# A change to a kernel

A Trainium2 kernel in raw Bass. Each change is traced through the code before it is run; then its result is given, and at the end why.

## The inputs

From the reference program:

~~~python
D_MODEL = 1024
BATCH = 1
SEQ = 256
DEPTH = 2
DEC_BATCH = 8
DEC_SEQ = 1
PAST_LEN = 1024
PAGE_SIZE = 128
N_EVEN = (DEPTH + 1) // 2
N_ODD = DEPTH // 2
MIX_WIDTH = D_MODEL
CONV_CH = MIX_WIDTH // 2
CONV_GROUPS = 8
CONV_W = 3
SGU_CH = MIX_WIDTH // 2
SGU_GROUPS = 4
SGU_GROUP_CH = SGU_CH // SGU_GROUPS
CHUNK = 128
N_HEADS = 16
HEAD_DIM = MIX_WIDTH // N_HEADS
N_KV_HEADS = 4
GROUP = N_HEADS // N_KV_HEADS
ROPE_DIM = HEAD_DIM // 4
ROPE_THETA = 500000.0
IDX_HEADS = 8
IDX_DIM = 64
IDX_ROPE_DIM = IDX_DIM // 4
TOPK_MAX = 256
Q_BLOCK = 64
D_FF = 256 * ((8 * D_MODEL // 3 + 255) // 256)
N_EXPERTS = 8
TOP_K = 2
D_EXPERT = D_MODEL
ALPHA = (2 * DEPTH) ** 0.25
BETA = (8 * DEPTH) ** -0.25
LN_EPS = 1e-5
EVEN_IN = 3 * CONV_CH + 2 * SGU_CH
EVEN_SPLITS = [CONV_CH, 2 * CONV_CH, 3 * CONV_CH, 3 * CONV_CH + SGU_CH]
Q_END = N_HEADS * HEAD_DIM
K_END = Q_END + N_KV_HEADS * HEAD_DIM
V_END = K_END + N_KV_HEADS * HEAD_DIM
QI_END = V_END + IDX_HEADS * IDX_DIM
~~~

The reference program's inputs, by name, type and shape:

~~~text
x_prompt: float32 [1, 256, 1024]
x_sample: float32 [8, 1, 1024]
cache_k: float32 [1, 80, 128, 4, 64]
cache_v: float32 [1, 80, 128, 4, 64]
cache_kidx: float32 [1, 80, 128, 64]
state_conv: float32 [1, 8, 2, 512]
page_table: int32 [8, 8]
ln1_g: float32 [2, 1024]
ln1_b: float32 [2, 1024]
ln2_g: float32 [2, 1024]
ln2_b: float32 [2, 1024]
w_in_even: float32 [1, 1024, 2560]
conv_w: float32 [1, 3, 512]
sgu_ln_g: float32 [1, 512]
sgu_ln_b: float32 [1, 512]
sgu_w: float32 [1, 4, 128, 128]
sgu_b: float32 [1, 4, 128]
w_out_even: float32 [1, 1024, 1024]
ffn_w1: float32 [1, 1024, 2816]
ffn_w3: float32 [1, 1024, 2816]
ffn_w2: float32 [1, 2816, 1024]
w_in_odd: float32 [1, 1024, 2120]
w_out_odd: float32 [1, 1024, 1024]
router_w: float32 [1, 1024, 8]
router_b: float32 [1, 8]
moe_w1: float32 [1, 8, 1024, 1024]
moe_w3: float32 [1, 8, 1024, 1024]
moe_w2: float32 [1, 8, 1024, 1024]
~~~

## The kernel

This version passes the check below. Parts that the changes do not touch are left out, as marked.

~~~python
from contextlib import ExitStack
import numpy as np
import concourse.bass as bass
from concourse import mybir
F32 = mybir.dt.float32
I32 = mybir.dt.int32
U32 = mybir.dt.uint32
ALU = mybir.AluOpType
ACT = mybir.ActivationFunctionType
AX = mybir.AxisListType.X
P = 128
D = 1024
KD = D // P
TP, TS = 256, 8
T = TP + TS
CH = 512
# ... lines 17 to 22 stand in the diff
RUN = 8
TOPK_P, TOPK_S = 64, 256
ALPHA = 4.0 ** 0.25
# ... lines 26 to 28 left out
NSLOT = 6
NB = 4
V_LN1G, V_LN1B, V_LN2G, V_LN2B, V_SG, V_SB, V_CW, NVEC = 0, 16, 32, 48, 64, 68, 72, 84
QI, KI, KK, VV, QQ = 0, 4, 5, 7, 9
ROPED = [QI, QI + 1, QI + 2, QI + 3, KI, KK, KK + 1] + [QQ + c for c in range(KD)]
class Count:
    def __init__(self, sem):
        self.sem, self.base, self.k, self.phase = sem, 0, 0, 0
    def inc(self, ins, by=1):
        ins.then_inc(self.sem, by)
        self.k += by
        return self.base + self.k
    def enter(self, i, per):
        self.start, self.per = self.base + self.k, per
        self.base, self.k, self.phase = self.start + i * per, 0, self.start
    def leave(self, n):
        assert self.k == self.per, (self.k, self.per)
        self.base, self.k = 0, self.start + n * self.per
        self.phase = 0
# ... lines 48 to 54 stand in the diff
        ctx.enter_context(nc.allow_non_contiguous_dma(reason="small tables and packed vectors"))
        def sb(name, shape, dt=F32):
            return ctx.enter_context(nc.sbuf_tensor(name, shape, dt))
        def sem(name):
            return ctx.enter_context(nc.semaphore(name))
        slot = [sb(f"slot{i}", [P, 4096]) for i in range(NSLOT)]
        xT = sb("xT", [P, KD, T])
        rT = sb("rT", [P, KD, T])
        sqT = sb("sqT", [P, KD, T])
# ... lines 64 to 72 stand in the diff
        one8 = sb("one8", [8, P])
        vecraw = sb("vecraw", [NVEC, P])
        vec = sb("vec", [P, NVEC])
# ... lines 76 to 78 left out
        silu = sb("silu", [P, 2, T])
        eps = sb("eps", [P, 1])
# ... lines 81 to 87 left out
        kvs = sb("kvs", [8, 512])
        kit = sb("kit", [P, 3, 64])
        wit = sb("wit", [P, 2, 8])
# ... lines 91 to 104 stand in the diff
        zext = scr[:, 0:4 * 258].rearrange("p (c t) -> p c t", c=4)
        vtok = scr[:, 1040:2064].rearrange("p (t c) -> p t c", t=2)
        wsT = scr[:, 3072:3584].rearrange("p (g i) -> p g i", g=4)
# ... lines 108 to 119 left out
        S = [scr[:, 2048 + 1024 * i:3072 + 1024 * i].rearrange("p (u h s) -> p u h s", u=2, h=2) for i in range(2)]
# ... lines 121 to 130 left out
        lgS = scr[:, 0:1152]
        SS = scr[:, 3072:3072 + 1032]
        bSS = scr[:, 4112:4112 + 1032]
# ... lines 134 to 142 stand in the diff
        slab_in = [sem(f"slab_in{s}") for s in range(NSLOT)]
        pool_consts, causal_w = sem("pool_consts"), sem("causal_w")
        group_done = sem("group_done")
# ... lines 146 to 152 stand in the diff
        z_done, z_t, z_copied = sem("z_done"), sem("z_t"), sem("z_copied")
        rot_done, roped = sem("rot_done"), sem("roped")
        tok_t, tok_copied = sem("tok_t"), sem("tok_copied")
        dots_done, rel_done, rel_used = sem("dots_done"), sem("rel_done"), sem("rel_used")
        sc_causal, bias_done, bias_causal = sem("sc_causal"), sem("bias_done"), sem("bias_causal")
        lg_done, lg_read, exp_done, prob_done = sem("lg_done"), sem("lg_read"), sem("exp_done"), sem("prob_done")
# ... lines 159 to 163 left out
        wib_in, wib_done, sdots, srel_done = sem("wib_in"), sem("wib_done"), sem("sdots"), sem("srel_done")
        score_done, new_masked, row_t, row_done = sem("score_done"), sem("new_masked"), sem("row_t"), sem("row_done")
        row_masked, mask_wide, mask_copied = sem("row_masked"), sem("mask_wide"), sem("mask_copied")
        k_in = [sem(f"k_in{i}") for i in range(2)]
        v_in = [sem(f"v_in{i}") for i in range(2)]
        qbd_done, k_t, k_copied = sem("qbd_done"), sem("k_t"), sem("k_copied")
# ... lines 170 to 182 stand in the diff
        EIN_ORDER = (4, 1, 2, 3, 0)
        G_EIN = KD
        G_MIX = G_EIN + 20
        G_EOUT = G_MIX + 4
        G_UP = G_EOUT + KD
# ... lines 188 to 196 stand in the diff
            return v[:, 0], v[:, 1]
        @block.sync
        def _(sp):
            last = [None] * NSLOT
# ... lines 201 to 218 left out
            before = [last[s] for s in S_UP]
# ... lines 220 to 232 left out
            before = [last[s] for s in S_DOWN]
# ... lines 234 to 262 left out
            def load_expert(s, e):
                if s < 4:
                    for v, w in zip(up_views(s), (moe_w1[0], moe_w3[0])):
                        src = w[bass.ds(e, 1), :, 256 * s:256 * s + 256]
                        load(s, v, src.rearrange("e (k p) n -> p (e k) n", p=P))
                else:
                    src = moe_w2[0][bass.ds(e, 1), :, 512 * (s - 4):512 * (s - 4) + 512]
                    load(s, slab(s, KD, 512), src.rearrange("e (k p) n -> p (e k) n", p=P))
# ... lines 271 to 279 left out
            sp.dma_start(kv(k_p), ktv[:, :, 0:256]).then_inc(kv_stored, 16)
            sp.dma_start(kv(v_p), ktv[:, :, 256:512]).then_inc(kv_stored, 16)
            sp.dma_start(ki_p[0, 0].rearrange("(t p) d -> p t d", p=P), kit[:, 0:2, :]).then_inc(kv_stored, 16)
            sp.dma_start(k_s[0, :, 0].rearrange("b h d -> b (h d)"), kvs[:, 0:256]).then_inc(kv_stored, 16)
            sp.dma_start(v_s[0, :, 0].rearrange("b h d -> b (h d)"), kvs[:, 256:512]).then_inc(kv_stored, 16)
            sp.dma_start(ki_s[0, :, 0], kit[0:8, 2, :]).then_inc(kv_stored, 16)
# ... lines 286 to 300 stand in the diff
        def _(pool):
            pool.memset(ones[:], 1.0 / D).then_inc(pool_consts, 1)
# ... lines 303 to 309 stand in the diff
                             (vecraw[16:32], ln1_b.rearrange("l (c p) -> (l c) p", p=P)),
                             (vecraw[32:48], ln2_g.rearrange("l (c p) -> (l c) p", p=P)),
                             (vecraw[48:64], ln2_b.rearrange("l (c p) -> (l c) p", p=P)),
# ... lines 313 to 332 left out
            pool.affine_select(out=wsr, in_=wsr, pattern=[[0, 4], [-1, P]], compare_op=ALU.is_ge, fill=0.0,
                               base=0, channel_multiplier=1).then_inc(causal_w, 1)
            pool.dma_start(conv_s[0, :, 0, :], str_[1:16:2, :]).then_inc(state_stored, 16)
            pool.wait_ge(idx_done, 1)
            kirows = cache_kidx[0].rearrange("n (r s) d -> (n r) (s d)", s=RUN)
            krows = cache_k[0].rearrange("n (r s) h d -> (n r) (s h d)", s=4)
# ... lines 339 to 348 stand in the diff
                pool.indirect_dma_start(out=dst, out_offset=None, in_=vrows,
                                        in_offset=off(0, b)).then_inc(v_in[b % 2], 16)
            for b in range(2):
                gather_ki(b)
            pool.wait_ge(x_ready, 4 + 2 * KD)
# ... lines 354 to 369 left out
            pool.affine_select(out=sc9, in_=sc9, pattern=[[-1, 8]], compare_op=ALU.is_equal, fill=NEG,
                               base=0, channel_multiplier=1).then_inc(new_masked, 1)
            for u in range(2, 2 * TS):
                pool.wait_ge(k_t, 2 * (u - 1))
                gather_k(u)
# ... lines 375 to 380 stand in the diff
            loads = [Count(s) for s in slab_in]
            got = [0]
            def arrived(s, by=16):
                loads[s].k += by
                pe.wait_ge(slab_in[s], loads[s].base + loads[s].k)
            def bank():
                g = done.base + done.k
                if done.phase + done.k >= NB:
                    pe.wait_ge(group_free, g - (NB - 1))
                return ps[(done.phase + done.k) % NB]
            def group(lhs, rhs, n, m=P):
                out = bank()[0:m, 0:T]
                for k in range(n):
                    mm = pe.matmul(out, lhs(k), rhs(k), start=(k == 0), stop=(k == n - 1))
                done.inc(mm)
            def stats(c, n, src, sq, ready):
                if c == 0 and got[0]:
                    pe.wait_ge(var_done, got[0])
                pe.wait_ge(*ready)
                squares[0] += 1
                pe.wait_ge(sq_done, squares[0])
                pe.matmul(ps[4][:, 0:T], ones[:], src[:, c, :], start=(c == 0), stop=(c == n - 1))
                mm = pe.matmul(ps[5][:, 0:T], ones[:], sq[:, c, :], start=(c == 0), stop=(c == n - 1))
                if c == n - 1:
                    mm.then_inc(stats_done, 1)
                    got[0] += 1
            squares = [0]
# ... lines 408 to 420 left out
            for c in range(KD):
                b = bank()
                for t in range(2):
                    pe.transpose(b[:, P * t:P * t + P], xtok[:, t, P * c:P * c + P], ident)
# ... lines 425 to 431 stand in the diff
            mm.then_inc(even_t, 1)
            for g in range(4):
                mm = pe.transpose(ps[7][:, P * g:P * g + P], wsr[:, g, :], ident)
            mm.then_inc(even_t, 1)
            pe.wait_ge(group_free, KD)
# ... lines 437 to 466 left out
            def up(s, xin):
                arrived(s, 32)
                for j in range(2):
                    for v in up_views(s):
                        group(lambda k: v[:, k, P * j:P * j + P], xin, KD)
# ... lines 472 to 533 left out
            for u in range(4):
                t, c0 = u // 2, 2 * (u % 2)
                L = P * (t + 1)
# ... lines 537 to 544 left out
            def logits(u):
                t, c0 = u // 4, 2 * (u % 4)
                L = P * (t + 1)
# ... lines 548 to 672 left out
            pe.wait_ge(x_ready, 4 + 3 * KD)
            for t in range(3):
                m = P if t < 2 else 8
                out = ps[6][0:m, 8 * t:8 * t + 8]
                for k in range(KD):
# ... lines 678 to 719 stand in the diff
            def squares(n, src, ready):
                for c in range(n):
                    act.wait_ge(ready[0], ready[1] + c + 1)
                    act.activation(sqT[:, c, :], src[:, c, :], ACT.Square).then_inc(sq_done, 1)
            def norm(n, dst, src, g, b):
                norms[0] += 1
                act.wait_ge(var_done, norms[0])
                act.activation(rstd[:], var[:], ACT.Sqrt, bias=eps[:, 0:1]).then_inc(std_done, 1)
                for c in range(n):
                    cen[0] += 1
                    act.wait_ge(centred, cen[0])
                    act.activation(dst[:, c, :], src[:, c, :], ACT.Identity, scale=vec[:, g + c:g + c + 1],
                                   bias=vec[:, b + c:b + c + 1]).then_inc(x_ready, 1)
            def silus(n, g0, first):
                for m in range(n):
                    act.wait_ge(group_done, g0 + 2 * m + 1)
                    act.wait_ge(group_free, g0 + 2 * m - 2)
                    act.activation(silu[:, m % 2, :], ps[(first + 2 * m) % NB][:, 0:T], ACT.Silu).then_inc(silu_done, 1)
# ... lines 738 to 744 stand in the diff
            with act.Fori(0, 2) as i:
                silus(10, G_UP + 20 * i, G_UP % NB)
# ... lines 747 to 752 stand in the diff
            for u in range(4):
                L = P * (u // 2 + 1)
# ... lines 755 to 761 left out
            def exps(u):
                L = P * (u // 4 + 1)
                for half in range(2):
                    act.wait_ge(lg_read, 2 * u + half + 1)
                    for c in range(2):
                        col = 4 * (u % 2) + 2 * half + c
                        row_ = S[u % 2][:, half, c, 0:L]
                        ins = act.activation(row_, row_, ACT.Exp, bias=stat[:, col:col + 1],
# ... lines 770 to 812 left out
            act.activation(SS, SS, ACT.Exp, bias=st8[:, 0:1], accum_out=st8[:, 1:2]).then_inc(sexp_done, 1)
            act.wait_ge(spt_done, 1)
            for a in range(2):
                act.copy(PTs[:, 4 * a:4 * a + 4, :].rearrange("p r q -> p (r q)"), ps[a][:, :]).then_inc(spt_copied, 1)
            act.copy(PTs[0:8, 8, :], ps[6][0:8, 0:P]).then_inc(spt_copied, 1)
            squares(KD, rT, (group_free, G_OOUT))
# ... lines 819 to 830 stand in the diff
            chain = Count(dchain)
            free = Count(group_free)
            norms = [0]
            def mark(ins):
                return chain.inc(ins)
            def link(ins):
                dve.wait_ge(dchain, chain.inc(ins))
            def filled(ahead=0):
                dve.wait_ge(group_done, free.base + free.k + 1 + ahead)
                return ps[(free.phase + free.k + ahead) % NB]
# ... lines 841 to 844 left out
            def norm(n, src):
                norms[0] += 1
                scale = float(KD // n)
                dve.wait_ge(stats_done, norms[0])
                link(V.tensor_scalar(mean[:], ps[4][:, 0:T], scale, None, ALU.mult))
                link(V.tensor_tensor(var[:], mean[:], mean[:], ALU.mult))
                V.scalar_tensor_tensor(out=var[:], in0=ps[5][:, 0:T], scalar=scale, in1=var[:],
                                       op0=ALU.mult, op1=ALU.subtract).then_inc(var_done, 1)
                dve.wait_ge(std_done, norms[0])
                link(V.reciprocal(rstd[:], rstd[:]))
                at = [mark(V.tensor_tensor(src[:, 0, :], src[:, 0, :], mean[:], ALU.subtract))]
                for c in range(n):
                    if c + 1 < n:
# ... lines 858 to 863 stand in the diff
            V.tensor_copy(vec[:], ps[6][:, 0:NVEC])
            V.tensor_copy(stT, ps[6][:, 128:192].rearrange("p (c n) -> p c n", c=4)).then_inc(even_tc, 1)
# ... lines 866 to 901 left out
            for t in range(2):
                ins = V.tensor_copy(vtok[:, t, :], ps[6 + t][:, :])
# ... lines 904 to 920 left out
            def hidden(m, dst):
                filled(1)
                b = ps[(free.phase + free.k + 1) % NB]
                free.inc(V.tensor_tensor(dst, silu[:, m % 2, :], b[:, 0:T], ALU.mult), 2)
            silus = Count(silu_done)
# ... lines 926 to 934 left out
            for m in range(2):
                silus.k += 1
                dve.wait_ge(silu_done, silus.base + silus.k)
# ... lines 938 to 943 stand in the diff
                n = ROPED[q]
                dve.wait_ge(rot_done, q + 1)
                mark(V.tensor_tensor(mean[:], hT[:, n, :], rope[:, 0, :], ALU.mult))
                link(V.tensor_tensor(var[:], ps[4 + q % 2][:, 0:T], rope[:, 1, :], ALU.mult))
                V.tensor_tensor(hT[:, n, :], mean[:], var[:], ALU.add).then_inc(roped, 1)
# ... lines 949 to 973 left out
            for u in range(4):
                t, c0 = u // 2, 2 * (u % 2)
                L = P * (t + 1)
                for half in range(2):
                    v = 2 * u + half
                    dve.wait_ge(rel_done, v + 1)
                    for c in range(2):
                        wgt = wit[:, t, 2 * (c0 + c) + half:2 * (c0 + c) + half + 1]
                        src = rel[half][:, c, 0:L]
                        if u % 2 == 0 and half == 0 and c == 0:
                            ins = V.tensor_scalar(sc[:, t, 0:L], src, wgt, None, ALU.mult)
                        else:
                            ins = V.scalar_tensor_tensor(out=sc[:, t, 0:L], in0=src, scalar=wgt, in1=sc[:, t, 0:L],
# ... lines 987 to 996 left out
            for t in range(2):
                L = P * (t + 1)
# ... lines 999 to 1002 left out
            def masked_logits(u):
                t = u // 4
                L = P * (t + 1)
# ... lines 1006 to 1018 left out
            def probs(u):
                L = P * (u // 4 + 1)
# ... lines 1021 to 1062 left out
            for a in range(2):
# ... lines 1064 to 1068 left out
                ins = V.tensor_reduce(out=score[:, a].rearrange("p r b -> p b r"),
# ... lines 1070 to 1094 left out
            dve.wait_ge(v_used, TS)
            for j in range(2):
                o = ps[4][:, 64 * j:64 * j + 64].rearrange("p (b x) -> p x b", b=8)
                V.tensor_copy(yT[lo, 4 * j:4 * j + 4, TP:T], o[lo, 0:4])
                ins = V.tensor_copy(yT[hi, 4 * j:4 * j + 4, TP:T], o[hi, 4:8])
# ... lines 1100 to 1163 stand in the diff
    rope = np.zeros((2, P, T), np.float32)
    rope[0] = 1.0
# ... lines 1166 to 1179 left out
def kernel(**inputs):
    import concourse.bacc as bacc
    from concourse.bass_utils import run_bass_kernel_spmd
    nc = bacc.Bacc("TRN2", target_bir_lowering=False, num_devices=1)
    arrays = {name: np.ascontiguousarray(inputs[name]) for name in INPUTS}
# ... lines 1185 to 1190 stand in the diff
    return tuple(got.results[0][f"out_{i}"] for i in range(len(OUTPUTS)))
~~~

## The check

Each version is built for the chip and then run in the instruction-level simulator with its race detector on. The run must end, and the outputs must be finite and agree with the reference within bounds. A version can fail by a data race, a semaphore race, a deadlock, NaN or inf, wrong values, a read of memory that it has not written, or a refusal by the build. The simulator fills memory that was never written with NaN and refuses most reads of bytes that still belong to an earlier tile.

## Change 1, to the kernel above

~~~diff
--- before.py
+++ after.py
@@ -17,6 +17,8 @@
 FF = 2816
 KF = FF // P
 NE = 8
+CAP = 112
+ROUNDS = -(-(TP + TS) // CAP)
 PAST, PAGE = 1024, 128
 NPOOL = 80
 NPG = PAST // PAGE
@@ -48,7 +50,7 @@
 def build(nc, x_prompt, x_sample, cache_k, cache_v, cache_kidx, state_conv, page_table,
           ln1_g, ln1_b, ln2_g, ln2_b, w_in_even, conv_w, sgu_ln_g, sgu_ln_b, sgu_w, sgu_b,
           w_out_even, ffn_w1, ffn_w3, ffn_w2, w_in_odd, w_out_odd, router_w, router_b,
-          moe_w1, moe_w3, moe_w2, c_square, c_rope, c_pick,
+          moe_w1, moe_w3, moe_w2, c_square, c_rope, c_pick, x_rows, r_rows,
           y_p, y_s, k_p, v_p, ki_p, conv_p, k_s, v_s, ki_s, conv_s, chunk_s):
     ctx = ExitStack()
     with ctx:
@@ -64,9 +66,10 @@
         hT = sb("hT", [P, KF, T])
         yT = sb("yT", [P, KD, T])
         scr = sb("scr", [P, 6144])
-        kbuf = [sb("kbuf", [P, 4 * 256]), hT[:, 17:21, :].rearrange("p c t -> p (c t)")[:, 0:1024]]
-        kibuf = [sb(f"kibuf{i}", [P, RUN * 64]) for i in range(2)]
-        square = sb("square", [P, 3, P])
+        cache = sb("cache", [P, 2048])
+        kbuf = [cache[:, 0:1024], hT[:, 17:21, :].rearrange("p c t -> p (c t)")[:, 0:1024]]
+        kibuf = [cache[:, 1024 + 512 * i:1536 + 512 * i] for i in range(2)]
+        square = sb("square", [P, 5, P])
         rope = sb("rope", [P, 2, T])
         pick = sb("pick", [8, P])
         ones = sb("ones", [P, P])
@@ -91,14 +94,32 @@
         wiT = sb("wiT", [8, T])
         stat = sb("stat", [P, 24])
         qiB = sb("qiB", [P, 8, 8])
-        rt = sb("rt", [P, 3, 48])
+        lgr = sb("lgr", [P, 3, 8])
+        top = sb("top", [P, 3, 8])
+        mxi = sb("mxi", [P, 3, 8], U32)
+        topi = sb("topi", [P, 3, 8])
+        gate = sb("gate", [P, 4, 3])
+        choice = sb("choice", [P, 3, 3, 8])
+        place = sb("place", [P, 3, 8])
+        tg = sb("tg", [P, 3, 8, 2])
+        rowk = sb("rowk", [P, 3, 2], I32)
+        tmp8 = sb("tmp8", [P, 3, 8])
+        tmp8b = sb("tmp8b", [P, 3, 8])
+        rowf = sb("rowf", [P, 2, 3])
+        cnt = sb("cnt", [P, 4])
+        npass = sb("npass", [1, 1], I32)
         iota8 = sb("iota8", [P, 8])
-        mxi = sb("mxi", [P, 8], U32)
+        iotac = sb("iotac", [P, ROUNDS * CAP])
+        tokg = sb("tokg", [P, ROUNDS * NE + 1, 2])
+        curi = sb("curi", [P, 1], I32)
+        curg = sb("curg", [P, 2])
+        fin = sb("fin", [P, 3, 16])
         mx8p = sb("mx8p", [P, 8])
-        one_cell = sb("one_cell", [1, 2])
         ident = square[:, 0, :]
         rot = square[:, 1, :]
         swap = square[:, 2, :]
+        before = square[:, 3, :]
+        all1 = square[:, 4, :]
         ps = [ctx.enter_context(nc.psum_tensor(f"ps{i}", [P, 512], F32)) for i in range(8)]
         xtok = scr[:, 0:2048].rearrange("p (t d) -> p t d", t=2)
         xstok = scr[0:8, 2048:3072]
@@ -134,9 +155,15 @@
         PTs = scr[:, 0:1152].rearrange("p (r q) -> p r q", r=9)
         st8 = scr[:, 5152:5168]
         mx8 = scr[0:8, 5168:5176]
-        combT = wiT
-        yacc = hT[:, KD:2 * KD, :]
-        ytile = hT[:, 0:12, 0:256]
+        flat = lambda a: a[:].rearrange("p c t -> p (c t)")
+        xrow = flat(hT)[:, 0:3072].rearrange("p (t d) -> p t d", t=3)
+        hg = flat(hT)[:, 3072:3072 + KD * CAP].rearrange("p (c s) -> p c s", c=KD)
+        xgT = flat(hT)[:, 4000:4000 + KD * CAP].rearrange("p (c s) -> p c s", c=KD)
+        xg = flat(rT)[0:CAP, 0:D]
+        orow = flat(yT)[0:CAP, 0:D]
+        sel = scr[:, 0:3 * NE * CAP].rearrange("p (t e s) -> p t e s", t=3, e=NE)
+        res = scr[:, :].rearrange("p (t k d) -> p t k d", t=3, k=2)
+        silug = silu[:].rearrange("p a t -> p (a t)")[:, 0:2 * CAP].rearrange("p (a s) -> p a s", a=2)
         def slab(s, k, n):
             return slot[s][:, 0:k * n].rearrange("p (k n) -> p k n", k=k)
         consts_in, x_in, even_in, idx_in = sem("consts_in"), sem("x_in"), sem("even_in"), sem("idx_in")
@@ -146,7 +173,7 @@
         group_free = sem("group_free")
         silu_done = sem("silu_done")
         even_t, even_tc = sem("even_t"), sem("even_tc")
-        resid_done, sq_done = sem("resid_done"), sem("sq_done")
+        sq_done = sem("sq_done")
         stats_done, var_done, std_done = sem("stats_done"), sem("var_done"), sem("std_done")
         centred, x_ready = sem("centred"), sem("x_ready")
         vt_done, vt_copied = sem("vt_done"), sem("vt_copied")
@@ -170,13 +197,17 @@
         slg_done, slg_copied, slg_t = sem("slg_done"), sem("slg_copied"), sem("slg_t")
         smax_done, sexp_done, sprob_done = sem("smax_done"), sem("sexp_done"), sem("sprob_done")
         spt_done, spt_copied, v_used, so_done = sem("spt_done"), sem("spt_copied"), sem("v_used"), sem("so_done")
-        route_in, route_done, gate_e, comb_done, comb_t, combT_done, comb_wide, comb_ready = (
-            sem("route_in"), sem("route_done"), sem("gate_e"), sem("comb_done"), sem("comb_t"),
-            sem("combT_done"), sem("comb_wide"), sem("comb_ready"))
-        yt_done, yt_copied = sem("yt_done"), sem("yt_copied")
+        route_in, route_done, gate_e = sem("route_in"), sem("route_done"), sem("gate_e")
+        xt_t, xt_copied, rows_stored = sem("xt_t"), sem("xt_copied"), sem("rows_stored")
+        chosen, counted, passes_ready = sem("chosen"), sem("counted"), sem("passes_ready")
+        sel_ready, sel_done, cur_ready = sem("sel_ready"), sem("sel_done"), sem("cur_ready")
+        xg_in, rowk_ready, gb_in = sem("xg_in"), sem("rowk_ready"), sem("gb_in")
+        res_in = [sem(f"res_in{t}") for t in range(3)]
+        zeros_ready, rows_cleared = sem("zeros_ready"), sem("rows_cleared")
+        fvar, fstd, final_ready = sem("fvar"), sem("fstd"), sem("final_ready")
         even_stored, state_stored, kv_stored, y_stored = (
             sem("even_stored"), sem("state_stored"), sem("kv_stored"), sem("y_stored"))
-        dchain = sem("dchain")
+        dchain, tchain = sem("dchain"), sem("tchain")
         block = ctx.enter_context(nc.Block())
         S_EIN, S_EOUT, S_UP, S_UPLAST = (0, 1, 2, 3, 4), (5, 0), (1, 2, 3, 4, 5), 0
         S_DOWN, S_OIN, S_OOUT = (1, 2, 3, 4), (5, 0, 1, 2, 3), (4, 5)
@@ -188,9 +219,9 @@
         G_DOWN = G_UP + 2 * KF
         G_OIN = G_DOWN + KD
         G_OOUT = G_OIN + 18
-        G_COMB = G_OOUT + KD
-        G_MOE = G_COMB + NE
-        G_EXP = 3 * KD
+        G_XG = G_OOUT + KD
+        G_MOE = G_XG + 2
+        G_EXP = KD + 2 + 2
         kdim = "(k p) n -> p k n"
         def up_views(s):
             v = slot[s][:, :].rearrange("p (w k n) -> p w k n", w=2, k=KD)
@@ -286,15 +317,18 @@
             for s in (4, 5):
                 slot_free(s, None)
                 load_expert(s, 0)
-            with sp.Fori(1, NE) as e:
+            sp.wait_ge(passes_ready, 1)
+            n = sp.value_load(npass[0:1, 0:1], min_val=NE, max_val=ROUNDS * NE)
+            with sp.Fori(1, n) as i:
                 for s in range(NSLOT):
-                    sp.wait_ge(group_done, G_MOE + (e - 1) * G_EXP + 4 * (s + 1))
-                    load_expert(s, e)
+                    sp.wait_ge(group_done, G_MOE + (i - 1) * G_EXP + (2 * (s + 1) if s < 4 else KD + 2 + s - 3))
+                    load_expert(s, i % NE)
             for t in range(3):
-                sp.wait_ge(yt_copied, 2 * (t + 1))
-                m = P if t < 2 else 8
-                dst = y_p[0, P * t:P * t + P, :] if t < 2 else y_s[:, 0, :]
-                sp.dma_start(dst.rearrange("p (c q) -> p c q", q=256), ytile[0:m, 4 * t:4 * t + 4, :]).then_inc(y_stored, 16)
+                sp.wait_ge(final_ready, t + 1)
+                if t < 2:
+                    sp.dma_start(y_p[0, P * t:P * t + P, :], res[:, t, 0, :]).then_inc(y_stored, 16)
+                else:
+                    sp.dma_start(y_s[:, 0, :], res[0:8, t, 0, :]).then_inc(y_stored, 16)
             for stored, n in ((even_stored, 3), (state_stored, 1), (kv_stored, 6), (y_stored, 3)):
                 sp.wait_ge(stored, 16 * n)
         @block.gpsimd
@@ -303,7 +337,11 @@
             pool.memset(one8[:], 1.0).then_inc(pool_consts, 1)
             pool.iota(iota8[:], pattern=[[1, 8]], base=0, channel_multiplier=0,
                       allow_small_or_imprecise_dtypes=True).then_inc(pool_consts, 1)
-            pool.memset(one_cell[:], 0.0).then_inc(pool_consts, 1)
+            pool.iota(iotac[:], pattern=[[1, ROUNDS * CAP]], base=1, channel_multiplier=0,
+                      allow_small_or_imprecise_dtypes=True).then_inc(pool_consts, 1)
+            for t in range(3):
+                pool.iota(tg[:, t, :, 0], pattern=[[0, 8]], base=P * t, channel_multiplier=1,
+                          allow_small_or_imprecise_dtypes=True).then_inc(pool_consts, 1)
             pool.memset(eps[:], EPS).then_inc(pool_consts, 1)
             n = 0
             for dst, src in ((vecraw[0:16], ln1_g.rearrange("l (c p) -> (l c) p", p=P)),
@@ -339,10 +377,10 @@
             vrows = cache_v[0].rearrange("n (r s) h d -> (n r) (s h d)", s=RUN)
             off = lambda a, b: bass.IndirectOffsetOnAxis(ap=idx[:, a, b:b + 1].bitcast(U32), axis=0)
             def gather_ki(b):
-                pool.indirect_dma_start(out=kibuf[b % 2][:], out_offset=None, in_=kirows,
+                pool.indirect_dma_start(out=kibuf[b % 2], out_offset=None, in_=kirows,
                                         in_offset=off(0, b)).then_inc(ki_in[b % 2], 16)
             def gather_k(u):
-                pool.indirect_dma_start(out=kbuf[u % 2][:], out_offset=None, in_=krows,
+                pool.indirect_dma_start(out=kbuf[u % 2], out_offset=None, in_=krows,
                                         in_offset=off(1 + u % 2, u // 2)).then_inc(k_in[u % 2], 16)
             def gather_v(b):
                 dst = (rT, sqT)[b % 2][:].rearrange("p c t -> p (c t)")[:, 0:RUN * 256]
@@ -375,6 +413,35 @@
             for b in range(2, TS):
                 pool.wait_ge(v_used, b - 1)
                 gather_v(b)
+            for a, v in enumerate((ln2_g, ln2_b)):
+                pool.dma_start(cache[:, D * a:D * a + D], v[1:2, :].to_broadcast([P, D])).then_inc(gb_in, 16)
+            pool.wait_ge(xt_copied, 6)
+            pool.dma_start(x_rows[0:TP, :].rearrange("(t p) d -> p t d", p=P), xrow[:, 0:2, :]).then_inc(rows_stored, 16)
+            pool.dma_start(x_rows[TP:T, :], xrow[0:8, 2, :]).then_inc(rows_stored, 16)
+            def gather_x(i, places):
+                pool.wait_ge(cur_ready, i + 1)
+                if places:
+                    pool.wait_ge(sel_done, places)
+                pool.indirect_dma_start(out=xg, out_offset=None, in_=x_rows,
+                                        in_offset=bass.IndirectOffsetOnAxis(ap=curi[0:CAP, 0:1].bitcast(U32), axis=0)
+                                        ).then_inc(xg_in, 16)
+            pool.wait_ge(rows_cleared, 16)
+            gather_x(0, 0)
+            pool.wait_ge(passes_ready, 1)
+            n = pool.value_load(npass[0:1, 0:1], min_val=NE, max_val=ROUNDS * NE)
+            with pool.Fori(0, n) as i:
+                pool.wait_ge(group_done, G_MOE + (i - 1) * G_EXP + KD + 2)
+                gather_x(i + 1, ROUNDS)
+                pool.wait_ge(group_free, G_MOE + (i + 1) * G_EXP)
+                pool.dma_start(r_rows[bass.ds(i * CAP, CAP), :], orow).then_inc(rows_stored, 16)
+            pool.wait_ge(rows_stored, 32 + 16 * n)
+            pool.wait_ge(rowk_ready, 1)
+            for t in range(3):
+                m = P if t < 2 else 8
+                for k in range(2):
+                    pool.indirect_dma_start(out=res[0:m, t, k, :], out_offset=None, in_=r_rows,
+                                            in_offset=bass.IndirectOffsetOnAxis(
+                                                ap=rowk[0:m, t, k:k + 1].bitcast(U32), axis=0)).then_inc(res_in[t], 16)
         @block.tensor
         def _(pe):
             done = Count(group_done)
@@ -425,7 +492,7 @@
                 done.inc(pe.transpose(b[:, TP:T], xstok[:, P * c:P * c + P], square[0:8, 0, 0:8]))
             pe.wait_ge(even_in, 16 * 12)
             pe.wait_ge(causal_w, 1)
-            pe.wait_ge(pool_consts, 5)
+            pe.wait_ge(pool_consts, 8)
             pe.transpose(ps[6][:, 0:NVEC], vecraw[:], square[0:NVEC, 0, 0:NVEC])
             for c in range(4):
                 mm = pe.transpose(ps[6][:, 128 + 16 * c:144 + 16 * c], str_[:, P * c:P * c + P], square[0:16, 0, 0:16])
@@ -678,42 +745,74 @@
                     pe.matmul(out, xT[:, k, P * t:P * t + m], wrt[:, k, :], start=(k == 0), stop=False)
                 mm = pe.matmul(out, one8[0:1, 0:m], wrb[:], start=False, stop=True)
                 mm.then_inc(route_done, 1)
-            pe.wait_ge(comb_done, 3)
-            for t in range(3):
-                m = P if t < 2 else 8
-                mm = pe.transpose(ps[7][0:8, P * t:P * t + m], rt[0:m, t, 40:48], square[0:m, 0, 0:m])
-            mm.then_inc(comb_t, 1)
-            pe.wait_ge(combT_done, 1)
-            for e in range(NE):
-                b = bank()
-                done.inc(pe.matmul(b[:, 0:T], square[0:8, 0, e:e + 1].to_broadcast([8, P]), combT[:],
-                                   start=True, stop=True))
-            with pe.Fori(0, NE) as e:
-                done.enter(e, G_EXP)
-                for s in range(NSLOT):
-                    loads[s].enter(e, 32 if s < 4 else 16)
-                    if s < 4:
-                        up(s, x)
-                    else:
-                        if s == 4:
-                            pe.wait_ge(group_free, G_MOE + e * G_EXP + 2 * KD)
-                        arrived(s)
-                        for j in range(4):
-                            group(lambda k: slab(s, KD, 512)[:, k, P * j:P * j + P], lambda k: hT[:, k, :], KD)
-                    loads[s].leave(NE)
-                done.leave(NE)
-            for c in range(KD):
-                stats(c, KD, rT, sqT, (resid_done, c + 1))
-            pe.wait_ge(x_ready, 4 + 4 * KD)
             for t in range(3):
                 m = P if t < 2 else 8
                 for a in range(2):
-                    n = 2 * t + a
-                    if n >= 2:
-                        pe.wait_ge(yt_copied, n - 1)
+                    q = 2 * t + a
+                    if q >= 2:
+                        pe.wait_ge(xt_copied, q - 1)
+                    else:
+                        pe.wait_ge(var_done, got[0])
                     for c in range(4):
-                        mm = pe.transpose(ps[6 + n % 2][0:m, P * c:P * c + P], xT[:, 4 * a + c, P * t:P * t + m], ident)
-                    mm.then_inc(yt_done, 1)
+                        mm = pe.transpose(ps[4 + q % 2][0:m, P * c:P * c + P], xT[:, 4 * a + c, P * t:P * t + m], ident)
+                    mm.then_inc(xt_t, 1)
+            pe.wait_ge(chosen, 1)
+            for t in range(4):
+                m = 8 if t == 2 else P
+                out = ps[7][0:m, 8 * t:8 * t + 8]
+                last = min(t, 2)
+                for k in range(last + 1):
+                    mk = P if k < 2 else 8
+                    w = before if k == t else all1
+                    mm = pe.matmul(out, w[0:mk, 0:m], choice[0:mk, 2, k, :], start=(k == 0), stop=(k == last))
+            mm.then_inc(counted, 1)
+            for r in range(ROUNDS):
+                for e in range(NE):
+                    out = ps[(6, 7, 6)[r]][0:CAP, 2 * e:2 * e + 2]
+                    for t in range(3):
+                        m = P if t < 2 else 8
+                        if e == 0:
+                            pe.wait_ge(sel_ready, 3 * r + t + 1)
+                        mm = pe.matmul(out, sel[0:m, t, e, :], tg[0:m, t, e, :], start=(t == 0), stop=(t == 2))
+                mm.then_inc(sel_done, 1)
+            def gathered():
+                for a in range(2):
+                    b = bank()
+                    for c in range(4):
+                        mm = pe.transpose(b[:, CAP * c:CAP * c + CAP], xg[:, P * (4 * a + c):P * (4 * a + c) + P],
+                                          square[0:CAP, 0, 0:CAP])
+                    done.inc(mm)
+            pe.wait_ge(xg_in, 16)
+            gathered()
+            pe.wait_ge(passes_ready, 1)
+            n = pe.value_load(npass[0:1, 0:1], min_val=NE, max_val=ROUNDS * NE)
+            with pe.Fori(0, n) as i:
+                done.enter(i, G_EXP)
+                for s in range(NSLOT):
+                    loads[s].enter(i, 32 if s < 4 else 16)
+                pe.wait_ge(group_free, done.base)
+                for s in range(4):
+                    arrived(s, 32)
+                    for j in range(2):
+                        b = bank()
+                        for a, v in enumerate(up_views(s)):
+                            for k in range(KD):
+                                mm = pe.matmul(b[:, CAP * a:CAP * a + CAP], v[:, k, P * j:P * j + P], xgT[:, k, :],
+                                               start=(k == 0), stop=(k == KD - 1))
+                        done.inc(mm)
+                pe.wait_ge(xg_in, 16 * (i + 2))
+                gathered()
+                pe.wait_ge(group_free, done.base + KD)
+                for s in (4, 5):
+                    arrived(s)
+                    b = bank()
+                    for k in range(KD):
+                        mm = pe.matmul(b[0:CAP, :], hg[:, k, :], slab(s, KD, 512)[:, k, :],
+                                       start=(k == 0), stop=(k == KD - 1))
+                    done.inc(mm)
+                for s in range(NSLOT):
+                    loads[s].leave(n)
+                done.leave(n)
         @block.scalar
         def _(act):
             norms, cen = [0], [0]
@@ -738,7 +837,7 @@
             vT = hT[:, 16:20, :]
             squares(4, vT, (group_free, G_EIN))
             act.wait_ge(even_tc, 2)
-            act.wait_ge(pool_consts, 5)
+            act.wait_ge(pool_consts, 8)
             norm(4, vT, vT, V_SG, V_SB)
             squares(KD, rT, (group_free, G_EOUT))
             norm(KD, xT, rT, V_LN1G, V_LN1B)
@@ -747,6 +846,11 @@
             silus(2, G_UP + 40, G_UP % NB)
             squares(KD, rT, (group_free, G_DOWN))
             norm(KD, xT, rT, V_LN2G, V_LN2B)
+            act.wait_ge(zeros_ready, 1)
+            act.dma_start(r_rows[NE * CAP:ROUNDS * NE * CAP, :].rearrange("(p a) (c q) -> p (a c) q", p=P, q=512),
+                          silu[:].rearrange("p a t -> p (a t)")[:, 0:512].unsqueeze(1)
+                          .to_broadcast([P, (ROUNDS - 1) * NE * CAP * 2 // P, 512])
+                          ).then_inc(rows_cleared, 16)
             act.wait_ge(tok_t, 1)
             act.copy(ktv[:, 0, :], ps[4][:, :]).then_inc(tok_copied, 1)
             act.copy(kvs[:], ps[6][0:8, :]).then_inc(tok_copied, 1)
@@ -819,12 +923,23 @@
             norm(KD, xT, rT, V_LN1G + 8, V_LN1B + 8)
             for t in range(3):
                 m = P if t < 2 else 8
-                act.wait_ge(route_in, t + 1)
-                act.activation(rt[0:m, t, 25:26], rt[0:m, t, 24:25], ACT.Exp).then_inc(gate_e, 1)
-            with act.Fori(0, NE) as e:
-                silus(KD, G_MOE + e * G_EXP, G_MOE % NB)
-            squares(KD, rT, (resid_done, 0))
-            norm(KD, xT, rT, V_LN2G + 8, V_LN2B + 8)
+                for a in range(2):
+                    q = 2 * t + a
+                    act.wait_ge(xt_t, q + 1)
+                    act.copy(xrow[0:m, t, 512 * a:512 * a + 512], ps[4 + q % 2][0:m, :]).then_inc(xt_copied, 1)
+                    if q == 1:
+                        act.wait_ge(route_in, 1)
+                        act.activation(gate[:, 1, :], gate[:, 0, :], ACT.Exp).then_inc(gate_e, 1)
+            act.wait_ge(passes_ready, 1)
+            act.wait_ge(rows_cleared, 16)
+            n = act.value_load(npass[0:1, 0:1], min_val=NE, max_val=ROUNDS * NE)
+            with act.Fori(0, n) as i:
+                for m in range(KD):
+                    act.wait_ge(group_done, G_MOE + i * G_EXP + m + 1)
+                    act.wait_ge(group_free, G_MOE + i * G_EXP + m - 1)
+                    act.activation(silug[:, m % 2, :], ps[(G_MOE + m) % NB][:, 0:CAP], ACT.Silu).then_inc(silu_done, 1)
+            act.wait_ge(fvar, 1)
+            act.activation(fin[:, :, 14], fin[:, :, 13], ACT.Sqrt, bias=eps[:, 0:1]).then_inc(fstd, 1)
         @block.vector
         def _(dve):
             V = nc.vector
@@ -858,6 +973,10 @@
                         at.append(mark(V.tensor_tensor(src[:, c + 1, :], src[:, c + 1, :], mean[:], ALU.subtract)))
                     dve.wait_ge(dchain, at[c])
                     V.tensor_tensor(src[:, c, :], src[:, c, :], rstd[:], ALU.mult).then_inc(centred, 1)
+            V.memset(lgr[:], 0.0)
+            V.memset(place[:], 0.0)
+            V.memset(fin[:], 1.0)
+            V.memset(tokg[:, ROUNDS * NE, :], 0.0)
             for c in range(KD):
                 free.inc(V.tensor_copy(xT[:, c, :], filled()[:, 0:T]))
             dve.wait_ge(even_t, 1)
@@ -938,6 +1057,7 @@
                 hidden(m, hT[:, 20 + m, :])
             residual(KD)
             norm(KD, rT)
+            V.memset(silu[:], 0.0).then_inc(zeros_ready, 1)
             ropes = [0]
             def turn():
                 q = ropes[0]
@@ -1100,64 +1220,133 @@
             ins.then_inc(so_done, 1)
             residual(KD)
             norm(KD, rT)
+            dve.wait_ge(route_done, 3)
+            V.tensor_copy(lgr[:, 0:2, :], ps[6][:, 0:16].rearrange("p (t e) -> p t e", t=2))
+            link(V.tensor_copy(lgr[0:8, 2, :], ps[6][0:8, 16:24]))
             for t in range(3):
-                m = P if t < 2 else 8
-                r = rt[0:m, t, :]
-                dve.wait_ge(route_done, 3)
-                link(V.tensor_copy(r[:, 0:8], ps[6][0:m, 8 * t:8 * t + 8]))
-                link(V.max(out=r[:, 8:16], in_=r[:, 0:8]))
-                V.tensor_tensor(r[:, 24:25], r[:, 9:10], r[:, 8:9], ALU.subtract).then_inc(route_in, 1)
-                link(V.max_index(mxi[0:m, :], r[:, 8:16], r[:, 0:8]))
-                link(V.tensor_copy(r[:, 16:24], mxi[0:m, :]))
-                dve.wait_ge(gate_e, t + 1)
-                link(V.tensor_scalar(r[:, 26:27], r[:, 25:26], 1.0, None, ALU.add))
-                link(V.reciprocal(r[:, 27:28], r[:, 26:27]))
-                link(V.tensor_tensor(r[:, 28:29], r[:, 27:28], r[:, 25:26], ALU.mult))
-                mark(V.tensor_scalar(r[:, 32:40], iota8[0:m, :], r[:, 16:17], r[:, 27:28], ALU.is_equal, ALU.mult))
-                link(V.tensor_scalar(r[:, 40:48], iota8[0:m, :], r[:, 17:18], r[:, 28:29], ALU.is_equal, ALU.mult))
-                V.tensor_tensor(r[:, 40:48], r[:, 40:48], r[:, 32:40], ALU.add).then_inc(comb_done, 1)
-            dve.wait_ge(comb_t, 1)
-            V.tensor_copy(combT[:], ps[7][0:8, 0:T]).then_inc(combT_done, 1)
-            for e in range(NE):
-                free.inc(V.tensor_copy(yT[:, e, :], filled()[:, 0:T]))
-            link(V.memset(yacc, 0.0))
+                mark(V.max(out=top[:, t, :], in_=lgr[:, t, :]))
+            dve.wait_ge(dchain, chain.k)
+            V.tensor_tensor(gate[:, 0, :], top[:, :, 1], top[:, :, 0], ALU.subtract).then_inc(route_in, 1)
+            for t in range(3):
+                mark(V.max_index(mxi[:, t, :], top[:, t, :], lgr[:, t, :]))
+            dve.wait_ge(dchain, chain.k)
+            link(V.tensor_copy(topi[:], mxi[:]))
+            wide = lambda a: a.unsqueeze(2).to_broadcast([P, 3, 8])
+            io = iota8[:].unsqueeze(1).to_broadcast([P, 3, 8])
+            for k in range(2):
+                mark(V.tensor_tensor(choice[:, k], io, wide(topi[:, :, k]), ALU.is_equal))
+            dve.wait_ge(dchain, chain.k)
+            V.tensor_tensor(choice[:, 2], choice[:, 0], choice[:, 1], ALU.add).then_inc(chosen, 1)
+            dve.wait_ge(gate_e, 1)
+            link(V.tensor_scalar(gate[:, 2, :], gate[:, 1, :], 1.0, None, ALU.add))
+            link(V.reciprocal(gate[:, 2, :], gate[:, 2, :]))
+            link(V.tensor_tensor(gate[:, 3, :], gate[:, 2, :], gate[:, 1, :], ALU.mult))
+            mark(V.tensor_tensor(tmp8[:], choice[:, 0], wide(gate[:, 2, :]), ALU.mult))
+            link(V.tensor_tensor(tmp8b[:], choice[:, 1], wide(gate[:, 3, :]), ALU.mult))
+            mark(V.tensor_tensor(tg[:, :, :, 1], tmp8[:], tmp8b[:], ALU.add))
+            dve.wait_ge(counted, 1)
+            mark(V.scalar_tensor_tensor(out=place[:, 0:2, :], in0=ps[7][:, 0:16].rearrange("p (t e) -> p t e", t=2),
+                                        scalar=1.0, in1=choice[:, 2, 0:2, :], op0=ALU.add, op1=ALU.mult))
+            mark(V.scalar_tensor_tensor(out=place[0:8, 2, :], in0=ps[7][0:8, 16:24],
+                                        scalar=1.0, in1=choice[0:8, 2, 2, :], op0=ALU.add, op1=ALU.mult))
+            link(V.reduce_max(cnt[:, 0:1], ps[7][:, 24:32], AX))
+            def sel_round(r):
+                if r:
+                    dve.wait_ge(sel_done, r)
+                for t in range(3):
+                    m = P if t < 2 else 8
+                    V.tensor_tensor(sel[0:m, t], iotac[0:m, CAP * r:CAP * r + CAP].unsqueeze(1).to_broadcast([m, NE, CAP]),
+                                    place[0:m, t, :].unsqueeze(2).to_broadcast([m, NE, CAP]),
+                                    ALU.is_equal).then_inc(sel_ready, 1)
+            def places(r):
+                dve.wait_ge(sel_done, r + 1)
+                link(V.tensor_copy(tokg[0:CAP, NE * r:NE * r + NE, :],
+                                   ps[(6, 7, 6)[r]][0:CAP, 0:2 * NE].rearrange("p (e a) -> p e a", a=2)))
+            def current(i):
+                V.tensor_copy(curi[0:CAP, :], tokg[0:CAP, bass.ds(i, 1), 0]).then_inc(cur_ready, 1)
+            sel_round(0)
+            mark(V.tensor_scalar(cnt[:, 1:2], cnt[:, 0:1], float(CAP), float(NE), ALU.is_gt, ALU.mult))
+            link(V.tensor_scalar(cnt[:, 2:3], cnt[:, 0:1], 2.0 * CAP, float(NE), ALU.is_gt, ALU.mult))
+            link(V.scalar_tensor_tensor(out=cnt[:, 3:4], in0=cnt[:, 1:2], scalar=float(NE), in1=cnt[:, 2:3],
+                                        op0=ALU.add, op1=ALU.add))
+            V.tensor_copy(npass[:], cnt[0:1, 3:4]).then_inc(passes_ready, 1)
+            places(0)
+            current(0)
+            sel_round(1)
+            places(1)
+            sel_round(2)
+            places(2)
+            over = float(NE * CAP - CAP)
+            mark(V.tensor_scalar(tmp8[:], place[:], CAP + 1.0, over, ALU.is_ge, ALU.mult))
+            link(V.tensor_scalar(tmp8b[:], place[:], 2.0 * CAP + 1.0, over, ALU.is_ge, ALU.mult))
+            link(V.tensor_tensor(tmp8[:], tmp8[:], tmp8b[:], ALU.add))
+            link(V.scalar_tensor_tensor(out=tmp8[:], in0=place[:], scalar=-1.0, in1=tmp8[:], op0=ALU.add, op1=ALU.add))
+            link(V.scalar_tensor_tensor(out=tmp8[:], in0=io, scalar=float(CAP), in1=tmp8[:], op0=ALU.mult, op1=ALU.add))
+            for k in range(2):
+                link(V.tensor_tensor(tmp8b[:], tmp8[:], choice[:, k], ALU.mult))
+                link(V.tensor_reduce(out=rowf[:, k, :], in_=tmp8b[:], axis=AX, op=ALU.add))
+                ins = V.tensor_copy(rowk[:, :, k], rowf[:, k, :])
+            ins.then_inc(rowk_ready, 1)
+            def gathered():
+                for a in range(2):
+                    free.inc(V.tensor_copy(xgT[:, 4 * a:4 * a + 4, :],
+                                           filled()[:, 0:4 * CAP].rearrange("p (c s) -> p c s", c=4)))
+            gathered()
             dve.wait_ge(group_free, free.k)
-            with dve.Fori(0, NE) as e:
-                free.enter(e, G_EXP)
-                silus.enter(e, KD)
-                chain.enter(e, KD + 1)
+            n = dve.value_load(npass[0:1, 0:1], min_val=NE, max_val=ROUNDS * NE)
+            with dve.Fori(0, n) as i:
+                free.enter(i, G_EXP)
+                silus.enter(i, KD)
+                chain.enter(i, 1)
+                link(V.tensor_copy(curg[0:CAP, :], tokg[0:CAP, bass.ds(i, 1), :].rearrange("p a b -> p (a b)")))
+                current(i + 1)
                 for m in range(KD):
                     silus.k += 1
                     dve.wait_ge(silu_done, silus.base + silus.k)
-                    s_ = silu[:, m % 2, :]
-                    link(V.tensor_tensor(s_, s_, yT[:, bass.ds(e, 1), :].rearrange("p a t -> p (a t)"), ALU.mult))
-                    hidden(m, hT[:, m, :])
-                for c in range(KD):
-                    free.inc(V.tensor_tensor(yacc[:, c, :], yacc[:, c, :], filled()[:, 0:T], ALU.add))
+                    free.inc(V.tensor_tensor(hg[:, m, :], silug[:, m % 2, :],
+                                             filled()[:, CAP:2 * CAP], ALU.mult))
+                gathered()
+                dve.wait_ge(rows_stored, 32 + 16 * i)
+                for a in range(2):
+                    b = filled()
+                    free.inc(V.tensor_scalar(orow[:, 512 * a:512 * a + 512], b[0:CAP, :], curg[0:CAP, 1:2], None,
+                                             ALU.mult))
                 dve.wait_ge(group_free, free.base + free.k)
-                link(V.memset(one_cell[:], 0.0))
-                chain.leave(NE)
-                silus.leave(NE)
-                free.leave(NE)
-            for c in range(KD):
-                V.scalar_tensor_tensor(out=rT[:, c, :], in0=xT[:, c, :], scalar=ALPHA, in1=yacc[:, c, :],
-                                       op0=ALU.mult, op1=ALU.add).then_inc(resid_done, 1)
-            norm(KD, rT)
+                chain.leave(n)
+                silus.leave(n)
+                free.leave(n)
+            tail = Count(tchain)
+            then = lambda ins: dve.wait_ge(tchain, tail.inc(ins))
+            dve.wait_ge(gb_in, 32)
             for t in range(3):
                 m = P if t < 2 else 8
-                for a in range(2):
-                    n = 2 * t + a
-                    dve.wait_ge(yt_done, n + 1)
-                    V.tensor_copy(ytile[0:m, 4 * t + 2 * a:4 * t + 2 * a + 2, :],
-                                  ps[6 + n % 2][0:m, :].rearrange("p (c q) -> p c q", c=2)).then_inc(yt_copied, 1)
+                a, b = res[0:m, t, 0, :], res[0:m, t, 1, :]
+                dve.wait_ge(res_in[t], 32)
+                then(V.scalar_tensor_tensor(out=a, in0=xrow[0:m, t, :], scalar=ALPHA, in1=a, op0=ALU.mult, op1=ALU.add))
+                then(V.tensor_tensor(a, a, b, ALU.add))
+                for h in range(2):
+                    ins = V.bn_stats(fin[0:m, t, 6 * h:6 * h + 6], a[:, 512 * h:512 * h + 512])
+                then(ins)
+                ins = V.bn_aggr(fin[0:m, t, 12:14], fin[0:m, t, 0:12])
+            ins.then_inc(fvar, 1)
+            dve.wait_ge(fstd, 1)
+            then(V.reciprocal(fin[:, :, 15], fin[:, :, 14]))
+            for t in range(3):
+                m = P if t < 2 else 8
+                a = res[0:m, t, 0, :]
+                then(V.tensor_scalar(a, a, fin[0:m, t, 12:13], fin[0:m, t, 15:16], ALU.subtract, ALU.mult))
+                then(V.tensor_tensor(a, a, cache[0:m, 0:D], ALU.mult))
+                V.tensor_tensor(a, a, cache[0:m, D:2 * D], ALU.add).then_inc(final_ready, 1)
 def constants():
-    square = np.zeros((3, P, P), np.float32)
+    square = np.zeros((5, P, P), np.float32)
     square[0] = np.eye(P)
     for h in (0, 64):
         for i in range(8):
             square[1, h + i + 8, h + i] = -1.0
             square[1, h + i, h + i + 8] = 1.0
     square[2] = np.roll(np.eye(P), 64, axis=0)
+    square[3] = np.triu(np.ones((P, P)), 1)
+    square[4] = 1.0
     inv = np.float32(500000.0) ** (-np.arange(8, dtype=np.float32) / np.float32(8))
     pos = np.concatenate([np.arange(TP), np.full(TS, PAST)]).astype(np.float32)
     ang = (pos[:, None] * inv[None, :].astype(np.float32)).astype(np.float32)
@@ -1185,6 +1374,9 @@
     arrays.update(constants())
     args = [nc.dram_tensor(name, a.shape, mybir.dt.from_np(a.dtype), kind="ExternalInput").ap()
             for name, a in arrays.items()]
+    scratch = [nc.dram_tensor(name, shape, F32, kind="Internal").ap()
+               for name, shape in (("x_rows", (T, D)), ("r_rows", (ROUNDS * NE * CAP, D)))]
+    args += scratch
     args += [nc.dram_tensor(f"out_{i}", shape, F32, kind="ExternalOutput").ap() for i, shape in enumerate(OUTPUTS)]
     build(nc, *args)
     got = run_bass_kernel_spmd(nc, [arrays], core_ids=[0])
~~~

### Trace

1. The diff, hunk by hunk.
 - Constants: CAP = 112, ROUNDS = 3.
 - `build` gains DRAM scratch `x_rows` [264,1024] and `r_rows` [2688,1024].
 - `cache` merges `kbuf[0]` and `kibuf`; `square` grows to 5 planes; router tiles replace `rt`.
 - Views: `xrow`, `hg`, `xgT` on hT; `xg` on rT; `orow` on yT; `sel` and `res` on scr; `silug` on silu.
 - Semaphores and group constants: G_XG, G_MOE = G_XG + 2, G_EXP = 12.
 - SP: `n` passes of expert loads, final stores from `res`.
 - Pool: iotas, row stores, gathers, `rowk` gathers.
 - PE: xT transposes, counts, selection matmuls, pass loop.
 - ACT: clear of `r_rows`, copies, gate, silu, final sqrt.
 - DVE: routing, pass loop, token-major norm.

2. Constants on Pool. The increments are ones, one8, iota8, iotac, three `tg` iotas and eps, which is 8, and both waits now say 8. DVE reads `iota8` after `even_t`, which PE raises after its wait for 8.

3. Counting. For t=0 PE uses `before`, strictly upper triangular, so row i sums choices j < i. For t=1 it is all1 then before; t=2 has K rows 128, 128, 8. t=3 has last=2 and all1 throughout, so every partition holds the totals. `place` is (count+1)*choice, and `iotac` starts at 1, so the slot is place-1. `npass` is 8 + 8*(max>112) + 8*(max>224). This is consistent.

4. Selection rounds. Banks are 6, 7, 6. Does round 1 overwrite the counts in ps[7]? DVE's `link(V.reduce_max(cnt[:, 0:1], ps[7][:, 24:32], AX))` completes before any `sel_ready`. Round 2 on ps[6] needs `sel_ready` 7, which follows `places(0)` in DVE order with its link. `sel` is rewritten only after `sel_done` r. Each 2-column group finishes before the next `start` clears the bank's bits, so no open sum is lost.

5. Row numbers. Pass i = e + 8r stores at 112i. The wanted row is 112(e+8r) + place-1-112r = 112e + place-1 + 784r, and `over` = 896-112 = 784. This agrees. Empty slots give token 0 and gate 0, which stays finite.

6. Transposes into ps[4] and ps[5]. q=0 and q=1 wait `var_done` at `got[0]`, DVE's last read of both banks; q=2 waits `xt_copied` 1. ACT copies q=0 and q=1, then waits `route_in`, which depends on the router matmuls issued earlier on PE. No cycle forms.

7. Pass loop, group counts. There are 8 up groups, 2 transposed banks and 2 down groups, so 12. SP waits 2, 4, 6, 8 for slots 0 to 3 and 11, 12 for slots 4 and 5, matching PE's order. Twelve is a multiple of NB = 4, so banks repeat. DVE frees 8 + 2 + 2 = 12, and `chain.enter(i, 1)` matches the single link.

8. Is `xg` overwritten too early in Pool's pass 0? Its wait is G_MOE-12+10 = G_MOE-2, which does not cover the first two transposes. But `gather_x(1)` also waits `cur_ready` 2, and DVE issues `current(1)` only after `dve.wait_ge(group_free, free.k)`, with G_MOE freed. For i=3 the wait G_MOE+34 covers the transposes of xg(3). For i=n-1 the gather reads tokg[n], at most index 24 of 25, zeroed by the memset. Rewriting `curi` in pass i follows the freed copies of xg(i), so its earlier gather has finished.

9. `orow`: DVE in pass i waits rows_stored 32+16i. Pass 0 needs both x_rows stores; pass 1 needs store 0; the last needs store n-2. Store i waits G_MOE+12(i+1). Only one pass store is in flight, so these counts are not ambiguous.

10. `silu` as the zero source. DVE's memset raises `zeros_ready`; ACT then issues the clear, and writes `silug` only after rows_cleared 16. Destination size: 1792*1024/128 = 14336 = 28*512, matching the broadcast count. Pool waits rows_cleared before any row store to `r_rows`.

11. The DRAM tensor `x_rows`: who orders its first read after its writes? Pool issues
 `pool.dma_start(x_rows[0:TP, :]...).then_inc(rows_stored, 16)` and
 `pool.dma_start(x_rows[TP:T, :], ...).then_inc(rows_stored, 16)`, then `pool.wait_ge(rows_cleared, 16)`, then `gather_x(0, 0)`. That call waits only `cur_ready` 1, since places is 0, and issues `indirect_dma_start(out=xg, ..., in_=x_rows, ...)`. No wait on rows_stored 32 stands before it.

12. Could another wait carry that order? rows_cleared counts ACT's clear of `r_rows`, a different transfer. `cur_ready` 1 comes from DVE's `current(0)`, whose ancestors are sel_done 1, counted, route_done and gate_e; none waits for rows_stored. DVE's first rows_stored wait is inside pass 0, after xg(0) was gathered, transposed and copied. Gather 1 waits sel_done 3 and `cur_ready` 2, and DVE issues `current(1)` before that pass's rows_stored wait, so gather 1 has no rows_stored wait in front of it either.

13. Does one Pool queue suffice? The Trainium skill's DMA page says two DMAs through the same engine are not ordered: a later one can read bytes that an earlier one has not finished writing, and the completion semaphore must be waited on before the dependent DMA is issued. The read and write of `x_rows` are therefore unordered. By contrast, the `r_rows` gather has `pool.wait_ge(rows_stored, 32 + 16 * n)` in front.

14. The rest. `res` overlays `sel` after sel_done 3. `fin` is filled before bn_stats, and the final norm links each step. `cache` is reloaded after v_used 6; the lines that raise it are left out. The SBUF total cannot be formed from the printed lines; growth is about 3 KiB. `i % NE` as a slice start and `value_load` on five engines rest on builder behaviour not shown.

15. Weighing. Arithmetic, counts and slot reuse hold. The fault met first is the missing order between the two `x_rows` stores and the first gather, present on every schedule as an absent edge. Stale rows would need unlucky timing, but the race detector should report the pair whatever the timing. The remaining doubt is whether it takes same-queue Pool DMAs as ordered. The forecast is a data race in DRAM.

Verdict before the run: it fails with a data race (chance of passing: 33 in 100).

### Result

The version failed with a data race.

~~~text
RaceCondition: Single-core race (core 0)
READ(x_rows) without proper synchronization with prior op WRITE(x_rows) that updates rows_stored to 16, but this READ only waited on rows_stored >= 0. Both are SDMA packets (numbered per (queue, engine) ring, over the whole run, in the order their producers registered them): prior is packets on SWDGE queue 0 (qPoolDynamic) engines 0,1,2,3,4,5,6,7,8,9,10,11,12,13,14,15 (#60 on engine 0); current is packet #62 on SWDGE queue 0 (qPoolDynamic) engine 0: one is a single packet on engine 0 and the other is sprayed over several engines, of which that one is not known to move, alone, the bytes both to [cut]
Prior Instruction I-493 :  PL DMACopy wait:S[xt_copied]>=6 out=[dt.float32@x_rows_set:[[1024, 128], [131072, 2], [1, 1024]]] in=[dt.float32@hT_set:[[5808, 128], [1024, 2], [1, 1024]]] queue=qPoolDynamic mode=Copy oob_is_err=True cce_op=AluOpType.bypass single_packet=False ant_dge_precooked=False  update:S[rows_stored]+=16
Current Instruction I-499 :  PL DMACopy out=[dt.float32@rT_set:[[2112, 112], [1, 1024]]] in=[dt.float32@x_rows_set:[[1024, 264], [1, 1024]], dt.uint32@curi_set:[[1, 112], [1, 1]], R[Pool_last_index_497]] queue=qPoolDynamic mode=Copy oob_is_err=True cce_op=AluOpType.bypass single_packet=False ant_dge_precooked=False  update:S[xg_in]+=16
~~~

## Trying a fix

Steps 11 to 13 found this fault. I-493 is the prompt-row store to `x_rows`, raising `rows_stored` to 16. I-499 is `gather_x(0, 0)`, which waited on `rows_stored` >= 0. The message is cut after "both to". Pool must wait for 32, both stores, which covers later gathers too.

~~~diff
--- before.py
+++ after.py
@@ -427,4 +427,5 @@
                                         ).then_inc(xg_in, 16)
             pool.wait_ge(rows_cleared, 16)
+            pool.wait_ge(rows_stored, 32)
             gather_x(0, 0)
             pool.wait_ge(passes_ready, 1)
~~~

Both stores to `x_rows` are issued before the new wait and need only `xt_copied` 6, so 32 is always reached and no cycle forms. Pass stores raise `rows_stored` only after this wait, so no count becomes ambiguous, and every gather follows it in Pool's order. The `r_rows` gathers already wait for `32 + 16 * n`. The remaining risk is a fault hidden behind this one, in the pass loop or the final norm. Chance of passing: 77 in 100.

The patched version passed the check.

The patched version passed: the wait for 32 cures the fault, and no further fault of the pass loop or the final norm showed. It was not run on a chip. The wait orders only what the data needs. It gives up the freedom of the first gather to start while the row stores are in flight, and keeps the whole change. The printed lines show no other place to mend.

## Why change 1 failed

The deciding rule is from the Trainium skill's DMA page: a DMA that reads bytes an earlier DMA writes is not ordered by the engine or queue both share; a wait for the first one's full completion count orders it. Even within one ring a read is not ordered after an earlier write, so issue order on Pool does not order this pair. `x_rows` is new with the change, so no earlier order covered it. A chip would be exposed to stale rows of `x_rows`; not run there.

The trace in hindsight. Steps 11 to 13 decided it, and they hold for the first gather. The recounts hold as well: 8 constants, 12 groups per pass, 28 repeats of 512 in the clear, and 784 for the row offset. The result settles step 15's doubt for this pair: the checker did not take the shared Pool queue as order. Gather 1 was not reported by the run; in the patched version the new wait stands before it on Pool, so it is covered too. Step 14 left the raising of `v_used` and the builder's handling of `i % NE` and `value_load` open; the patched version keeps those lines and passed.

To carry over. When a change sends data through a DRAM scratch tensor and gathers it back, check that each gather is issued after the full completion count of every store whose bytes it may read. The wait may stand on the issuing engine, or on another engine whose later signal the issuing engine waits for. A shared DMA queue alone does not give that order.
